# A change to a kernel

A Trainium2 kernel in Tile for eight cores. Each change is traced through the code before it is run; then its result is given, and at the end why.

## The inputs

From the reference program:

~~~python
D_MODEL = 1024
BATCH = 1
SEQ = 1024
DEPTH = 1
N_META = 16
D_MIX = D_MODEL
EPS = 1e-6
DIFF_HEADS = 4
DIFF_QK_DIM = 64
DIFF_V_DIM = 2 * DIFF_QK_DIM
DIFF_WIDTH = DIFF_HEADS * DIFF_V_DIM
ATTN_BLOCK = 128
REL_BUCKETS = 32
REL_MAX_DIST = 128
HGRN_HEADS = 4
HGRN_EXPAND = 128
HGRN_WIDTH = D_MIX - DIFF_WIDTH
HGRN_HEAD_V = HGRN_WIDTH // HGRN_HEADS
HGRN_KDIM = HGRN_HEADS * HGRN_EXPAND
HGRN_CHUNK = 16
COL_SIZES = [DIFF_HEADS * 2 * DIFF_QK_DIM,
             DIFF_HEADS * 2 * DIFF_QK_DIM,
             DIFF_WIDTH,
             HGRN_KDIM,
             HGRN_KDIM,
             HGRN_WIDTH,
             HGRN_WIDTH]
IN_COLS = sum(COL_SIZES)
SPLITS = [int(s) for s in np.cumsum(COL_SIZES)[:-1]]
D_FF = 2816
CONV_WIDTH = 3
kernel_name = "hymba_diffattn_hgrn2_convffn_layer"
_drawn_inputs = setup_float32
def setup_float32(seed: int = 0) -> dict:
    key = jax.random.key(0)
    ks = jax.random.split(key, 17)
    f32 = jnp.float32
    def nrm(k, shape, s):
        return jax.random.normal(k, shape, f32) * s
    def gain(k, shape):
        return 1.0 + 0.02 * jax.random.normal(k, shape, f32)
    return {
        "x": nrm(ks[0], (BATCH, SEQ, D_MODEL), 1.0),
        "meta_tokens": nrm(ks[1], (N_META, D_MODEL), 1.0),
        "rel_bias_table": nrm(ks[2], (REL_BUCKETS, DIFF_HEADS), 0.5),
        "hgrn_lb_logits": nrm(ks[3], (DEPTH + 1, HGRN_KDIM), 0.1),
        "ln_mix_pre": gain(ks[4], (DEPTH, D_MODEL)),
        "ln_mix_post": gain(ks[5], (DEPTH, D_MODEL)),
        "w_in": nrm(ks[6], (DEPTH, D_MODEL, IN_COLS), D_MODEL ** -0.5),
        "diff_lambda": nrm(ks[7], (DEPTH, 4, DIFF_QK_DIM), 0.1),
        "diff_subln": gain(ks[8], (DEPTH, DIFF_V_DIM)),
        "hgrn_gnorm": gain(ks[9], (DEPTH, HGRN_HEAD_V)),
        "w_out": nrm(ks[10], (DEPTH, D_MIX, D_MODEL), D_MIX ** -0.5),
        "ln_ffn_pre": gain(ks[11], (DEPTH, D_MODEL)),
        "ln_ffn_post": gain(ks[12], (DEPTH, D_MODEL)),
        "w_ffn_up": nrm(ks[13], (DEPTH, D_MODEL, 2 * D_FF), D_MODEL ** -0.5),
        "ffn_conv_w": nrm(ks[14], (DEPTH, CONV_WIDTH, 2 * D_FF), CONV_WIDTH ** -0.5),
        "ffn_conv_b": nrm(ks[15], (DEPTH, 2 * D_FF), 0.01),
        "w_ffn_down": nrm(ks[16], (DEPTH, D_FF, D_MODEL), D_FF ** -0.5),
    }
def setup_float32(seed=0):
    import zlib
    import numpy as np
    out = dict(_drawn_inputs(seed))
    spreads = {}
    factors = {'ln_mix_post': 3.299,
     'diff_subln': 4.154,
     'hgrn_gnorm': 5.17,
     'ln_ffn_pre': 3.39,
     'ln_ffn_post': 4.999,
     'ffn_conv_b': 6.939}
    for name, (base, spread) in spreads.items():
        noise = np.random.default_rng([zlib.crc32(name.encode()), seed]).standard_normal(out[name].shape)
        drawn = base * np.exp(spread * noise) if base else spread * noise
        out[name] = __import__('jax').numpy.asarray(drawn.astype(out[name].dtype))
    for name, factor in factors.items():
        out[name] = (out[name] * factor).astype(out[name].dtype)
    return out
def setup_inputs():
    return {k: jnp.asarray(v).astype(jnp.bfloat16) for k, v in setup_float32(0).items()}
~~~

## The kernel

This version passes the check below. Parts that the changes do not touch are left out, as marked.

~~~python
import math
import ml_dtypes
import numpy as np
import concourse.bass as bass
import concourse.tile as tile
from concourse import mybir
from concourse.replica_groups import get_cc_xor_peer_info
BF = mybir.dt.bfloat16
F32 = mybir.dt.float32
I16 = mybir.dt.int16
A = mybir.AluOpType
AF = mybir.ActivationFunctionType
AX = mybir.AxisListType
D = 1024
KT = 8
NM = 16
SEQ = 1024
L = NM + SEQ
FF = 2816
FS = 384
EPS = 1e-6
LAM_INIT = 0.2
CL = 40.0
GROUPS = [list(range(8))]
ORDER = """
hank wl pk:0 pl z1:0 z1:1 lower_bound2 z1a:0 z1a:1 lam2 rbo z2p:0 z2p:1 pq eka:0 z2:0 z3:0 z3a:0 z2:1 z2k:0 zqm z3:1 z3a:1 zq z2k:1 pi mg z4k:0 z4q:0 z3d rc z4k:1 kb:0 kb:1 z4q:1 ei em wl2 ekm pk:1 ekb:1 pg ekb:0 qd k2 k1 ro ekb:1 eka:1 rm:6:1 k3 eg rm:4:1 rm:6:0 z0 xoc k1 rm:6:1 rm:4:1 pv:0 rm:5:1 mm rm:6:0 rm:5:1 mm pt0 rm:5:0 eg sg rm:5:0 rm:4:0 pv:1 rm:7:1 pv:2 sg qb rm:4:0 rm:7:0 mh rm:7:1 pv:3 rm:7:0 pt0 rm:2:0 rm:0:0 mr:1 rm:2:0 mh pu mr:1 z0 ev rm:0:0 sc:0 vtt mq rm:3:0 chain:0 vtt mr:1 mq chain:1 sc:1 sp:1:2 rm:1:0 ms:1 sc:2 sp:1:2 rm:3:0 chain:2 rm:1:0 chain:3 k4 sp:1:1 sp:1:6 se vx sp:1:0 mr:0 ms:1 sg hb sc:3 sp:1:1 sp:1:6 po mr:0 sp:1:0 sp:1:5 mr:0 sp:1:4 sp:1:5 pvs:1 hb ms:0 vx sp:0:0 sp:1:4 sp:0:3 wsc:0 o1 o1 wsc:1 ms:0 sp:0:1 sp:0:0 sp:1:3 sp:0:2 o1 sp:0:3 sp:0:2 sp:0:1 sp:1:3 pvm:1:0 pvs:0 o2v o2 o2 pvm:0:0 pvm:0:1 pvm:0:2 pvm:0:3 sp:1:7 on:0:0 on:0:1 pvm:1:1 pvm:1:2 o3 pvm:1:3 pvm:1:4 sp:1:7 pvm:1:5 pvm:1:6 on:0:0 pvm:1:7 on:1:0 ht on:1:0 on:1:1 ot:0:1 ot:0:0 wm:1 ot:1:0 ht ot:0:0 ot:1:1 ot:0:1 wm:2 wh:0 ot:1:0 ot:1:1 sa wh:1
"""
def input_shard_spec():
    return {}
def _consts():
    ident = np.eye(128, dtype=np.float32).astype(ml_dtypes.bfloat16)
    anti = np.eye(128, dtype=np.float32)[::-1].copy().astype(ml_dtypes.bfloat16)
    d = np.arange(384) - 127
    n = np.maximum(d, 0)
    nf = np.maximum(n, 1).astype(np.float32)
    large = 16 + (np.log(nf / np.float32(16)) / np.float32(math.log(8)) * np.float32(16)).astype(np.int32)
    bucket = np.where(n < 16, n, np.minimum(large, 31))
    oneh = np.zeros((33, 384), np.float32)
    for x in range(384):
        if d[x] < 0:
            oneh[32, x] = -1e30
        else:
            oneh[bucket[x], x] += 1.0
            oneh[31, x] -= 1.0
    oneh = oneh.astype(ml_dtypes.bfloat16)
    leaf = np.triu(np.ones((128, 128), np.int16))
    core = np.zeros((8, 128, 4), np.float32)
    for c in range(8):
        core[c, :, 0] = float(c % 2 == 0)
        core[c, :, 1] = float(c % 2 == 1)
        core[c, :, 2] = float(c < 4)
        core[c, :, 3] = float(c >= 4)
    return ident, anti, oneh, leaf, core
def kernel(tc, ins, outs):
    nc = tc.nc
    V, S, P, T = nc.vector, nc.scalar, nc.gpsimd, nc.tensor
    ident_np, anti_np, oneh_np, leaf_np, core_np = _consts()
    c_ident = nc.inline_tensor(ident_np, name="c_ident")
    c_anti = nc.inline_tensor(anti_np, name="c_anti")
    c_oneh = nc.inline_tensor(oneh_np, name="c_oneh")
    c_leaf = nc.inline_tensor(leaf_np, name="c_leaf")
    c_core = nc.inline_tensor(core_np, name="c_core")
    ET = mybir.EngineType
    pid = nc.partition_id([ET.PE, ET.DVE, ET.Pool])
    head = pid // 2
    par = pid % 2
    fs0 = pid * 256 + pid * 3 // 4 * 128
    fsr = [2 * r + r * 3 // 4 for r in range(8)]
    own = par * 512 + NM
    oth = par * -512 + (NM + 512)
    x2 = ins["x"][0]
    w_in = ins["w_in"][0].rearrange("(k p) c -> p k c", p=128)
    wo_src = ins["w_out"][0].rearrange("(k p) c -> p k c", p=128)
    wu_src = ins["w_ffn_up"][0].rearrange("(k p) c -> p k c", p=128)
    wd_in = ins["w_ffn_down"][0]
    out2 = outs[0][0]
    with (
        tc.sbuf_pool(name="sb", bufs=1) as sb,
        tc.psum_pool(name="psb", bufs=1) as psb,
        tc.tile_pool(name="dr", bufs=1, space=bass.MemoryType.DRAM) as dr,
        tc.manual_schedule(),
    ):
        free = [1]
        def bank_free(*b):
            free[:0] = b
        def bank_take(*b):
            for i in b:
                free.remove(i)
        def bk(i, name):
            return psb.tile([128, 512], F32, name=name, tag=f"b{i}")
        def bkh(i, name):
            return psb.tile([128, 1024], BF, name=name, tag=f"b{i}")
        def nxt():
            b = free.pop(0)
            free.append(b)
            return b
        def ab(name):
            return bk(nxt(), name)
        def abh(name):
            return bkh(nxt(), name)
        def st(shape, dt, name):
            return pool[-1].tile(shape, dt, name=name)
        pool = [sb]
        rS = st([128, 8, 128], BF, "rS")
        rH = st([128, 8, 66], BF, "rH")
        rA = st([128, 8, 130], BF, "rA")
        KP = ((0, 1, 0), (1, 1, 0), (2, 2, 0), (4, 4, 0), (0, 4, 1), (4, 4, 1))
        KX = {(c, k0 + k): (i, k) for i, (k0, n, c) in enumerate(KP) for k in range(n)}
        rX = [st([128, 8, n, 64], BF, f"rX{i}") for i, (_, n, _) in enumerate(KP)]
        rG = [[st([128, 8, 64], BF, f"rG{j}{c}") for c in range(2)] for j in range(3)]
        rO = [st([128, 8, 512], BF, f"rO{j}") for j in range(2)]
        rR = st([128, 8, 128], BF, "rR")
        va_x = st([128, 8, 129], BF, "va_x")
        shared = [va_x[:], rR[:], rS[:], rH[:], rA[:], *[r[:] for r in rX], *[r[:] for q in rG for r in q], *[r[:] for r in rO]]
        ident = st([128, 128], BF, "ident")
        anti = st([128, 128], BF, "anti")
        oneh = st([33, 384], BF, "oneh")
        leaf = st([128, 128], I16, "leaf")
        core = st([128, 4], F32, "core")
        vec1 = st([8, 128], BF, "vec1")
        vec2 = st([4, 128], BF, "vec2")
        vec = st([48, 128], BF, "vec")
        tabx = st([33, 1], BF, "tabx")
        lamv = st([128, 4, 64], BF, "lamv")
        wo = st([128, KT, D], BF, "wo")
        wu = st([128, KT, 2 * FS], BF, "wu")
        xo = st([128, KT, 130], BF, "xo")
        phase_a = tc.sbuf_pool(name="pa", bufs=1)
        pool.append(phase_a.__enter__())
        xT = st([128, KT, L], BF, "xT")
        wf = st([128, KT, 128], BF, "wf")
        wq = st([128, KT, 128], BF, "wq")
        wi = st([128, KT, 128], BF, "wi")
        wg = st([128, KT, 128], BF, "wg")
        wqk = st([128, KT, 128], BF, "wqk")
        wv = st([128, KT, 128], BF, "wv")
        xm = st([16, D], BF, "xm")
        S.dma_start(out=vec1[:], in_=ins["ln_mix_pre"][0].rearrange("(k p) -> k p", p=128))
        S.dma_start(out=ident[:], in_=c_ident[:, :])
        S.dma_start(out=xm[:], in_=ins["meta_tokens"][:, :])
        S.preload_act_table_set("natural_log_exp_and_others")
        SY = nc.sync
        def ldx(k):
            SY.dma_start(out=xT[:, k, NM:L], in_=x2[:, k * 128:(k + 1) * 128], transpose=True)
        for k in range(KT):
            ldx(k)
        spid = SY.partition_id()
        shead = spid // 2
        sfs0 = spid * 256 + spid * 3 // 4 * 128
        for ks in (slice(0, 4), slice(4, 8)):
            SY.dma_start(out=wqk[:, ks, 0:64], in_=w_in[:, ks, bass.ds(spid * 64, 64)])
            SY.dma_start(out=wqk[:, ks, 64:128], in_=w_in[:, ks, bass.ds(512 + spid * 64, 64)])
        SY.dma_start(out=wq[:], in_=w_in[:, :, bass.ds(1536 + shead * 128, 128)])
        SY.dma_start(out=wi[:], in_=w_in[:, :, bass.ds(2560 + shead * 128, 128)])
        SY.dma_start(out=wv[:], in_=w_in[:, :, bass.ds(1024 + shead * 128, 128)])
        SY.dma_start(out=wg[:], in_=w_in[:, :, bass.ds(3072 + shead * 128, 128)])
        def ldp(out, src):
            P.dma_start(out=out, in_=src)
        TH = NM + 512
        onesr = st([128, TH], BF, "onesr")
        ones = sb.tile([128, 128], BF, name="ones")
        V.memset(ones[:], 1.0)
        V.memset(onesr[:], 1.0)
        V.memset(tabx[:], 1.0)
        V.memset(vec[:], 0.0)
        ldp(wf[:], w_in[:, :, bass.ds(2048 + head * 128, 128)])
        ldp(oneh[:], c_oneh[:, :])
        ldp(tabx[0:32, :], ins["rel_bias_table"][:, bass.ds(head, 1)])
        ldp(vec2[0:2, :], ins["hgrn_lb_logits"][:, bass.ds(head * 128, 128)])
        ldp(vec2[2:3, :], ins["hgrn_gnorm"][:, :])
        ldp(vec2[3:4, :], ins["diff_subln"][:, :])
        ldp(core[:], c_core[bass.ds(pid, 1), :, :].rearrange("a p c -> (a p) c"))
        ldp(lamv[:].rearrange("p a b -> p (a b)"), ins["diff_lambda"][0].rearrange("a b -> (a b)").partition_broadcast(128))
        onef = st([1, 1], BF, "onef")
        V.memset(onef[:], 1.0)
        epsc = sb.tile([128, 1], F32, name="epsc")
        V.memset(epsc[:], EPS)
        Ab = st([128, 4, 128], BF, "Ab")
        warm = bk(0, "warm")
        for i in range(4):
            T.matmul(warm[:], ones[:], onesr[:, 0:512], start=True, stop=True)
        Am = st([16, 16], BF, "Am")
        stH = st([128, 8, 66], BF, "stH")
        stA = st([128, 8, 130], BF, "stA")
        qT = st([128, L], BF, "qT")
        kT = st([128, L], BF, "kT")
        va_m = st([16, 129], BF, "va_m")
        vown = st([128, 4, 129], BF, "vown")
        rn = st([128, 1], F32, "rn")
        rno = st([128, 4], F32, "rno")
        mxp = st([128, 3, 8], F32, "mxp")
        V.memset(Am[:], 0.0)
        V.memset(va_m[:], 1.0)
        V.memset(mxp[:], -3e38)
        V.memset(rn[:], 0.0)
        P.memset(qT[64:128, :], 0.0)
        P.memset(kT[64:128, :], 0.0)
        P.memset(kT[64:65, :], 1.0)
        V.memset(vown[:, :, 128:129], 1.0)
        with tc.collective(replica_groups=GROUPS, shared_outs=shared, sems=22) as cc:
            sems = list(cc.sems)
            def send_ag(dst, src, pat="R p f -> S p R f"):
                s = sems.pop()
                cc.remote_dma_broadcast_einops(dst, src, remote_sem=s, repeat=pat)
                cc.wait_inc(s, 16, acquire=[dst])
            def send_aa(dst, src):
                s = sems.pop()
                cc.remote_dma_broadcast_einops(dst, src, remote_sem=s, rearrange="R p S f -> S p R f")
                cc.wait_inc(s, 16, acquire=[dst])
            X = {}
            vt1 = sb.tile([128, 8], F32, name="vt1")
            pv = bkh(4, "pv")
            T.transpose(pv[:, 0:8], vec1[:, :], ident[0:8, 0:8])
            V.tensor_copy(vt1[:], pv[:, 0:8])
            for k in range(KT):
                T.transpose(pv[:, 16 + k * 16:16 + (k + 1) * 16], xm[:, k * 128:(k + 1) * 128], ident[0:16, 0:16])
            V.tensor_copy(xT[:, :, 0:NM], pv[:, 16:144].rearrange("p (k t) -> p k t", t=16))
            vt2 = sb.tile([128, 4], F32, name="vt2")
            lbt = st([128, 4], F32, "lbt")
            lb = lbt[:, 2:3]
            def lower_bound():
                pv2 = X["pv2"]
                V.tensor_copy(vt2[:], pv2[:, 0:4])
                V.tensor_tensor(lbt[:, 0:1], vt2[:, 1:2], vt2[:, 0:1], A.subtract)
                V.tensor_scalar(lbt[:, 0:1], lbt[:, 0:1], CL, -CL, A.min, A.max)
            def lower_bound2():
                S.activation(lbt[:, 1:2], lbt[:, 0:1], AF.Exp)
                S.activation(ls[:, 2:4], ls[:, 0:2], AF.Exp)
                V.tensor_scalar(lbt[:, 1:2], lbt[:, 1:2], 1.0, None, A.add)
                V.reciprocal(lbt[:, 2:3], lbt[:, 1:2])
                V.tensor_tensor(lbt[:, 3:4], lbt[:, 2:3], core[:, 0:1], A.mult)
# ... lines 232 to 234 left out
            def lam():
                lv = lamv[:].rearrange("p (a b) c -> p a b c", b=2)
                V.tensor_tensor(lt[:], lv[:, :, 0, :], lv[:, :, 1, :], A.mult)
                V.tensor_reduce(ls[:, 0:2], lt[:], axis=AX.X, op=A.add)
            def lam2():
                V.tensor_tensor(ls[:, 4:5], ls[:, 3:4], ls[:, 2:3], A.subtract)
                V.tensor_scalar(ls[:, 4:5], ls[:, 4:5], -LAM_INIT, None, A.add)
                V.scalar_tensor_tensor(fm[:], ls[:, 4:5], core[:, 1:2], core[:, 0:1], A.mult, A.add)
# ... lines 243 to 248 left out
            for k in range(KT):
                sq = pool[-1].tile([128, L], BF, name="sq", tag="sq", bufs=3)
# ... lines 251 to 304 left out
            G = st([128, TH], F32, "G")
# ... lines 306 to 308 left out
            EQ = st([128, TH], BF, "EQ")
            EK = st([128, TH], BF, "EK")
# ... lines 311 to 314 left out
            QX = st([128, 16, 4, 32], BF, "QX")
# ... lines 316 to 342 left out
            vt = sb.tile([128, 48], F32, name="vt")
            sub8 = sb.tile([128, 1], F32, name="sub8")
            pt = {}
            def tp():
                return pool[-1].tile([128, 128], F32, name="Tp", tag="Tp", bufs=5)
            def proj_own(dst, w):
                for k in range(KT):
                    T.matmul(dst[:], w[:, k, :], xg[:, k, bass.ds(own, 512)], start=k == 0, stop=k == KT - 1)
            def meta(w, m0):
                for k in range(KT):
                    T.matmul(mb[:, m0:m0 + 16], w[:, k, :], xg[:, k, 0:NM], start=k == 0, stop=k == KT - 1,
                             skip_group_check=True)
            def pl():
                T.matmul(psq[1][:], ones[:], sq7[:, 0:512], start=False, stop=True)
            def mg():
                meta(wqk, 64)
                meta(wg, 48)
                for w, c0 in ((wi, 96), (wv, 224)):
                    for k in range(KT):
                        T.matmul(mb[0:16, c0:c0 + 128], xg[:, k, 0:NM], w[:, k, :], start=k == 0, stop=k == KT - 1,
                                 skip_group_check=True)
                T.matmul(mb[0:16, 80:81], rb[:, 0:16], onef[:], start=True, stop=True, skip_group_check=True)
                for b in range(4):
                    T.matmul(mb[:, 81 + b:82 + b], rb[:, NM + b * 128:NM + (b + 1) * 128], onef[:], start=True, stop=True,
                             skip_group_check=True)
            HS = (slice(0, NM + 256), slice(NM + 256, TH))
            HX = (slice(NM, NM + 256), slice(NM + 256, TH))
            def z1(h):
                a, x = HS[h], HX[h]
                V.tensor_tensor(zf[:, x], pf[:, h * 256:h * 256 + 256], rown[:, x], A.mult)
                if h == 0:
                    V.tensor_tensor(zf[:, 0:NM], mb[:, 16:32], rown[:, 0:NM], A.mult)
                V.tensor_scalar(zf[:, a], zf[:, a], -CL, None, A.max)
            def z1a(h):
                a, x = HS[h], HX[h]
                S.activation(ef[:, a], zf[:, a], AF.Exp, scale=-1.0)
                S.activation(l1[:, x], ef[:, x], AF.Ln, bias=1.0)
                S.activation(lf[:, x], ef[:, x], AF.Ln, bias=1.0, scale=lb)
                if h == 0:
                    S.activation(l1[:, 0:NM], ef[:, 0:NM], AF.Ln, bias=1.0, scale=core[:, 0:1])
                    S.activation(lf[:, 0:NM], ef[:, 0:NM], AF.Ln, bias=1.0, scale=lbt[:, 3:4])
            def z2(h):
                a = HS[h]
                V.tensor_tensor_scan(G[:, a], lf[:, a], l1[:, a], 0.0 if h == 0 else G[:, NM + 255:NM + 256], A.add, A.subtract)
            def z2p(h):
                a = HS[h]
                P.tensor_tensor(kk[:, a], lf[:, a], l1[:, a], A.subtract)
            def z2k(h):
                a = HS[h]
                S.activation(kk[:, a], kk[:, a], AF.Exp)
                S.activation(kk[:, a], kk[:, a], AF.Identity, bias=-1.0)
            def z3(h):
                a, x = HS[h], HX[h]
                V.tensor_tensor(Dl[:, x].rearrange("p (c t) -> p c t", t=32), Gc[:, 8 * h:8 * h + 8, :],
                                Gc[:, 8 * h:8 * h + 8, 15:16].to_broadcast([128, 8, 32]), A.subtract)
                if h == 0:
                    V.tensor_scalar(Dl[:, 0:NM], G[:, 0:NM], G[:, 7:8], None, A.subtract)
            def z3a(h):
                a = HS[h]
                S.activation(EK[:, a], Dl[:, a], AF.Exp, scale=-1.0)
                S.activation(EQ[:, a], Dl[:, a], AF.Exp)
            def hank():
                pbk = X["pbk"]
                vrow = st([1, 384], BF, "vrow")
                V.tensor_copy(vrow[:], pbk[0:1, 0:384])
                vdr = dr.tile([1, 384], BF, name="vdr")
                P.dma_start(out=vdr[:], in_=vrow[:])
                va_ = vdr[:]
                SY.dma_start(out=hk[:], in_=bass.AP(tensor=va_.tensor, offset=va_.offset, ap=[[1, 128], [1, 256]]))
            def wl():
                for k in range(0, KT, 2):
                    k_ = (k + 4) % 8
# ... lines 415 to 424 left out
            Gm = Gc[:, :, 15]
            def z3d():
                Gb = Gc[:, :, 15].rearrange("p (b j) -> p b j", j=4)
                V.tensor_tensor(P5[:, 0, :].rearrange("p (b j) -> p b j", j=4), Gb[:, :, 3:4].to_broadcast([128, 4, 4]), Gb, A.subtract)
                V.tensor_scalar(P5[:, 1, 0:4], Gm[:, 0:4], G[:, 7:8], None, A.subtract)
                V.tensor_tensor(P5[:, 1, 4:16].rearrange("p (b j) -> p b j", j=4), Gb[:, 1:4, :],
                                Gb[:, 0:3, 3:4].to_broadcast([128, 3, 4]), A.subtract)
                V.tensor_tensor(dend[:], G[:, TH - 1:TH], Gm[:, 15:16], A.subtract)
                for d in range(1, 4):
                    P.tensor_tensor(P5[:, 1 + d, d:16], Gm[:, d:16], Gm[:, 0:16 - d], A.subtract)
                S.activation(P5[:, 0:2, :], P5[:, 0:2, :], AF.Exp)
                S.activation(dend[:], dend[:], AF.Exp)
                S.activation(P5[:, 2:5, :], P5[:, 2:5, :], AF.Exp)
            def kb(h):
                cs = slice(8 * h, 8 * h + 8)
                V.tensor_tensor(klB[:, h * 256:h * 256 + 256].rearrange("p (c t) -> p c t", t=32),
                                kl[:, NM + h * 256:NM + h * 256 + 256].rearrange("p (c t) -> p c t", t=32),
                                P5[:, 0, cs].unsqueeze(2).to_broadcast([128, 8, 32]), A.mult)
            def qd():
                for d in range(1, 4):
                    f = P5[:, 1 + d, :].rearrange("p (b j) -> p b j", j=4)[:, :, d:4].unsqueeze(3).to_broadcast([128, 4, 4 - d, 32])
                    P.tensor_tensor(QXb[:, :, 0:4 - d, d, :], QXb[:, :, d:4, 0, :], f, A.mult)
            def qb():
                P.tensor_tensor(qB[:].rearrange("p (c t) -> p c t", t=32), QX[:, :, 0, :],
                                P5[:, 1, :].unsqueeze(2).to_broadcast([128, 16, 32]), A.mult)
            def ro():
                S.activation(roth[:], psq[1][:], AF.Ln, bias=epsc[:], scale=1.0 / D)
                S.activation(roth[:], roth[:], AF.Exp, scale=-0.5)
            def rbo():
                P.tensor_copy(rb[:, 0:TH], rown[0:1, :])
            def pq():
                X["pq"] = bk(4, "pq")
                proj_own(X["pq"], wq)
                meta(wq, 32)
            def zq():
                sc = -(128.0 ** -0.5)
                V.scalar_tensor_tensor(qh[:, NM:TH], X["pq"][:], sc, rown[:, NM:TH], A.mult, A.mult)
            def zqm():
                V.scalar_tensor_tensor(qh[:, 0:NM], mb[:, 32:48], -(128.0 ** -0.5), rown[:, 0:NM], A.mult, A.mult)
            def z4k(h):
                a = HS[h]
                V.scalar_tensor_tensor(kl[:, a], EK[:, a], 1e30, kk[:, a], A.min, A.mult)
            def z4q(h):
                x = HX[h]
                V.scalar_tensor_tensor(QX[:, 8 * h:8 * h + 8, 0, :], EQ[:, x].rearrange("p (c t) -> p c t", t=32), 1e30,
                                       qh[:, x].rearrange("p (c t) -> p c t", t=32), A.min, A.mult)
                if h == 0:
                    V.scalar_tensor_tensor(qlm[:], EQ[:, 0:NM], 1e30, qh[:, 0:NM], A.min, A.mult)
            def z0():
                S.activation(E0[:], G[:, NM:TH], AF.Exp)
                yield
                P.tensor_tensor(q0[:], qh[:, NM:TH], E0[:], A.mult)
            def pi():
                X["pi"] = bk(6, "pi")
                for b in range(4):
                    for k in range(KT):
                        T.matmul(X["pi"][:, b * 128:(b + 1) * 128], xg[:, k, bass.ds(par * 512 + (NM + b * 128), 128)],
                                 wi[:, k, :], start=k == 0, stop=k == KT - 1)
            def em():
                S.activation(va_m[:, 0:128], mb[0:16, 224:352], AF.Copy, scale=rn[0:16, 0:1])
                S.copy(zg[:, 0:NM], mb[:, 48:64])
            def wl2():
                for h_ in range(2):
                    SY.dma_start(out=wu[:, :, h_ * FS:(h_ + 1) * FS], in_=wu_src[:, :, bass.ds(sfs0 + h_ * FF, FS)])
            def ei():
                S.activation(vm[:], mb[0:16, 96:224], AF.Copy, scale=rn[0:16, 0:1])
                for b in range(4):
                    S.activation(vh[:, b, :], X["pi"][:, b * 128:(b + 1) * 128], AF.Copy, scale=rno[:, b:b + 1])
            def pg():
                X["pg"] = bk(7, "pg")
                proj_own(X["pg"], wg)
            def eg():
                S.copy(zg[:, NM:TH], X["pg"][:])
                bank_free(7)
                yield
                P.tensor_tensor(zg[:], zg[:], rown[:], A.mult)
            def sg():
                V.tensor_scalar(zc[:], zg[:], -CL, None, A.max)
                yield
                S.activation(zc[:], zc[:], AF.Exp, scale=-1.0)
                S.activation(zc[:], zc[:], AF.Ln, bias=1.0)
                S.activation(zc[:], zc[:], AF.Exp, scale=-1.0)
                yield
                P.tensor_tensor(zg[:], zg[:], zc[:], A.mult)
            def k1():
                pk = bkh(3, "pk")
                for b in range(4):
                    T.transpose(pk[:, b * 128:(b + 1) * 128], klB[:, b * 128:(b + 1) * 128], ident[:])
                T.transpose(pk[0:16, 512:640], kl[:, 0:NM], ident[:])
                yield
                V.tensor_copy(klT[:], pk[:, 0:512].rearrange("p (b c) -> p b c", c=128))
                V.tensor_copy(klm[:], pk[0:16, 512:640])
            def k2():
                pa = X["pa"] = bk(4, "pa")
                T.matmul(pa[:], zer[:], xg[:, 0, 0:512], start=True, stop=False, skip_group_check=True)
                for c in range(16):
                    b, j = c // 4, c % 4
                    T.matmul(pa[j * 32:(j + 1) * 32, c * 32:(b + 1) * 128], kl[:, NM + c * 32:NM + c * 32 + 32],
                             QX[:, c, 0:4 - j, :].rearrange("p d t -> p (d t)"), start=False, stop=c == 15, skip_group_check=True)
            def k3():
                V.copy_predicated(Ab[:], leaf[:].unsqueeze(1).to_broadcast([128, 4, 128]),
                                  X["pa"][:].rearrange("p (b t) -> p b t", t=128))
                bank_free(4)
            def k4():
                V.copy_predicated(Am[:], leaf[0:16, 0:16], X["pam"][0:16, 128:144])
            def pt0():
                X["pam"] = bk(6, "pam")
                T.matmul(X["pam"][0:16, 128:144], kl[:, 0:NM], qlm[:], start=True, stop=True)
                T.matmul(X["pam"][:, 256:384], klm[:], vm[:], start=True, stop=True)
                yield
                X["Tp", 0] = tp()
                V.tensor_copy(X["Tp", 0][:], X["pam"][:, 256:384])
            def pu():
                X["pu"] = bk(5, "pu")
                for b in range(4):
                    T.matmul(X["pu"][:, b * 128:(b + 1) * 128], klT[:, b, :], vh[:, b, :], start=True, stop=True)
            def chain(b):
                Tn = X["Tp", b + 1] = tp()
                V.scalar_tensor_tensor(Tn[:], X["Tp", b][:], P5[:, 1, 4 * b + 3:4 * b + 4], X["pu"][:, b * 128:(b + 1) * 128], A.mult, A.add)
            def sc(b):
                S.copy(Sc[:, b, :], X["Tp", b][:])
            def se():
                V.tensor_scalar(Se[:], X["Tp", 4][:], dend[:], None, A.mult)
                send_ag(rS[:], Se[:])
            def po():
                po, pom = X["po"], X["pom"] = bk(5, "po"), bk(6, "pom")
                T.matmul(pom[:, 0:16], vm[:], Am[:], start=True, stop=True)
                for b in range(4):
                    T.matmul(po[:, b * 128:(b + 1) * 128], vh[:, b, :], Ab[:, b, :], start=b == 0, stop=False, skip_group_check=True)
                    T.matmul(po[:, b * 128:(b + 1) * 128], Sc[:, b, :], qB[:, b * 128:(b + 1) * 128],
                             start=False, stop=False, skip_group_check=True)
            def o1():
                po, pom = X["po"], X["pom"]
                V.tensor_scalar(S0[:], rS[:, bass.ds(head * 2, 1), :].rearrange("p a c -> p (a c)"), core[:, 1:2], None, A.mult)
                yield
                T.matmul(po[:], S0[:], q0[:], start=False, stop=True, skip_group_check=True)
                yield
                S.activation(osq[:, 0:NM], pom[:, 0:NM], AF.Square)
                S.activation(osq[:, NM:TH], po[:], AF.Square)
            def o2():
                pom = X["pom"]
                pn = ab("pn")
                T.matmul(pom[:, 16:32], ones[:], osq[:, 0:NM], start=True, stop=True)
                T.matmul(pn[:], ones[:], osq[:, NM:TH], start=True, stop=True)
                yield
                S.activation(rh[:, 0:NM], pom[:, 16:32], AF.Ln, bias=epsc[:], scale=1.0 / 128)
                S.activation(rh[:, NM:TH], pn[:], AF.Ln, bias=epsc[:], scale=1.0 / 128)
                S.activation(rh[:], rh[:], AF.Exp, scale=-0.5)
            def o2v():
                gn = vt2[:, 2:3]
                V.scalar_tensor_tensor(zg[:, 14:16], X["pom"][:, 14:16], gn, zg[:, 14:16], A.mult, A.mult)
                V.scalar_tensor_tensor(zg[:, NM:TH], X["po"][:], gn, zg[:, NM:TH], A.mult, A.mult)
            def o3():
                V.tensor_tensor(stH[:, :, 0:2], zg[:, 14:16].unsqueeze(1).to_broadcast([128, 8, 2]),
                                rh[:, 14:16].unsqueeze(1).to_broadcast([128, 8, 2]), A.mult)
                V.tensor_tensor(stH[:, :, bass.ds(par * -2 + 2, 64)], zg[:, NM:TH].rearrange("p (b t) -> p b t", t=64),
                                rh[:, NM:TH].rearrange("p (b t) -> p b t", t=64), A.mult)
                send_aa(rH[:], stH[:])
            def xc(b):
                return slice(NM + b * 128, NM + (b + 1) * 128)
            def pk(i):
                X["pqk", i] = bk(i, "pqk")
                for k in range(KT):
                    T.matmul(X["pqk", i][:], wqk[:, k, :], xg[:, k, bass.ds((own, oth)[i], 512)],
                             start=k == 0, stop=k == KT - 1)
            def rc():
                V.tensor_copy(rno[:], mb[:, 81:85])
                V.tensor_copy(rn[0:16, 0:1], mb[0:16, 80:81])
            def eka(i):
                r_ = rown[:, NM:TH] if i == 0 else roth[:]
                V.scalar_tensor_tensor(qT[0:64, bass.ds((own, oth)[i], 512)], X["pqk", i][0:64, :], 0.125, r_[0:64, :], A.mult, A.mult)
            def ekb(i):
                r_ = rown[:, NM:TH] if i == 0 else roth[:]
                if i:
                    S.copy(tk[64:128, 0:512], X["pqk", i][64:128, :])
                    yield
                    P.tensor_tensor(kT[0:64, bass.ds(oth, 512)], tk[64:128, 0:512], r_[64:128, :], A.mult)
                    return
                V.tensor_tensor(kT[0:64, bass.ds((own, oth)[i], 512)], X["pqk", i][64:128, :], r_[64:128, :], A.mult)
            def ekm():
                V.scalar_tensor_tensor(qT[0:64, 0:NM], mb[0:64, 64:80], 0.125, rown[0:64, 0:NM], A.mult, A.mult)
                V.tensor_tensor(kT[0:64, 0:NM], mb[64:128, 64:80], rown[64:128, 0:NM], A.mult)
            def pv(b4):
                if b4 == 0:
                    X["pvx"] = bk(0, "pvx")
                for k in range(KT):
                    T.matmul(X["pvx"][:, b4 * 128:(b4 + 1) * 128], xg[:, k, bass.ds(par * 512 + (NM + b4 * 128), 128)], wv[:, k, :],
                             start=k == 0, stop=k == KT - 1)
            def ev():
                for b in range(4):
                    S.activation(vown[:, b, 0:128], X["pvx"][:, b * 128:(b + 1) * 128], AF.Copy, scale=rno[:, b:b + 1])
                bank_free(0)
            def vx():
                sem = sems.pop()
                V.tensor_copy(va_x[:, bass.ds(par * 4, 4), :], vown[:])
                yield
                for arm in tc.SwitchCoreId([mybir.EngineType.Pool], n=128):
                    c4 = 4 * (arm.logical % 2)
                    peer = get_cc_xor_peer_info(arm.logical, 1, node_id_4=arm.node_id_4)
                    frm = get_cc_xor_peer_info(arm.logical ^ 1, 1, node_id_4=arm.node_id_4)
                    cc.remote_dma(va_x[:, c4:c4 + 4, :], vown[:], remote_sem=sem, pid=peer.peer_pid,
                                  routing_id=peer.peer_routing_id, dma_engine_mask=peer.peer_dma_mask)
                    cc.wait_inc(sem, bin(frm.peer_dma_mask).count("1"), acquire=[va_x[:, 4 - c4:8 - c4, :]])
            def mm():
                psm = ab("psm")
                for j in range(8):
                    T.matmul(psm[:, j * 16:(j + 1) * 16], qT[:, xc(j)], kT[:, 0:NM], start=True, stop=j > 0)
                    if j == 0:
                        T.matmul(psm[:, 0:16], hk[:, 128:256], anti[:, 112:128], start=False, stop=True)
                T.matmul(psm[0:2, 256:272], qT[:, 14:16], kT[:, 0:NM], start=True, stop=False)
                T.matmul(psm[0:2, 256:272], hk[:, 14:16], anti[:, 0:16], start=False, stop=True)
                yield
                V.tensor_reduce(mxp[:, 2, :], psm[:, 0:128].rearrange("p (j t) -> p j t", t=16), axis=AX.X, op=A.max)
                V.tensor_reduce(mxh[:], psm[0:2, 256:272], axis=AX.X, op=A.max)
                V.tensor_scalar(negh[:], mxh[:], -1.0, None, A.mult)
            def rm(j, pc):
                n = min(4, j + 1 - pc * 4) * 128
                sn = ab("sn")
                T.matmul(sn[:, 0:n], qT[:, xc(j)], kT[:, NM + pc * 512:NM + pc * 512 + n], start=True, stop=False, skip_group_check=True)
                if pc == j // 4:
                    o = (j % 4) * 128
                    T.matmul(sn[:, o:o + 128], hk[:, 0:128], anti[:], start=False, stop=j % 4 == 0, skip_group_check=True)
                if j > 0 and pc == (j - 1) // 4:
                    o = ((j - 1) % 4) * 128
                    T.matmul(sn[:, o:o + 128], hk[:, 128:256], anti[:], start=False, stop=True, skip_group_check=True)
                yield
                V.tensor_reduce(mxp[:, pc, j:j + 1], sn[:, 0:n], axis=AX.X, op=A.max)
            def mr(hf):
                hs = slice(hf * 4, hf * 4 + 4)
                V.tensor_tensor(mxp[:, 0, hs], mxp[:, 0, hs], mxp[:, 2, hs], A.max)
                if hf:
                    V.tensor_tensor(mxp[:, 0, hs], mxp[:, 0, hs], mxp[:, 1, hs], A.max)
                V.tensor_scalar(negm[:, hs], mxp[:, 0, hs], -1.0, None, A.mult)
                yield
                pmr = ab("pmr")
                for j4 in range(4):
                    T.matmul(pmr[0:1, j4 * 128:(j4 + 1) * 128], negm[:, hf * 4 + j4:hf * 4 + j4 + 1], ident[:], start=True, stop=True)
                yield
                S.copy(qT[64:65, NM + hf * 512:NM + (hf + 1) * 512], pmr[0:1, :])
            def mh():
                pmh = ab("pmh")
                T.matmul(pmh[0:1, 0:2], negh[:], ident[0:2, 0:2], start=True, stop=True)
                yield
                S.copy(qT[64:65, 14:16], pmh[0:1, 0:2])
            def scores(hf, kb, dst):
                jb = max(kb, 4 * hf)
                n = (4 * hf + 4 - jb) * 128
                T.matmul(dst[:, 0:n], kT[:, xc(kb)], qT[:, NM + jb * 128:NM + jb * 128 + n], start=True, stop=False, skip_group_check=True)
                if kb >= 4 * hf:
                    T.matmul(dst[:, 0:128], anti[:], hk[:, 0:128], start=False, stop=False, skip_group_check=True)
                if jb <= kb + 1 < 4 * hf + 4:
                    o = (kb + 1 - jb) * 128
                    T.matmul(dst[:, o:o + 128], anti[:], hk[:, 128:256], start=False, stop=True, skip_group_check=True)
                yield
                p_ = st([128, n], BF, f"pt{hf}_{kb}")
                S.activation(p_[:], dst[:, 0:n], AF.Exp)
                pt[hf, kb] = (p_, jb)
            def ms(hf):
                q0c = NM + hf * 512
                pst = ab("pst")
                T.matmul(pst[0:16, 0:512], kT[:, 0:NM], qT[:, q0c:q0c + 512], start=True, stop=hf == 1, skip_group_check=True)
                if hf == 0:
                    T.matmul(pst[0:16, 0:128], anti[:, 112:128], hk[:, 128:256], start=False, stop=True, skip_group_check=True)
                yield
                S.activation(ptm[:, 2 + hf * 512:2 + (hf + 1) * 512], pst[0:16, 0:512], AF.Exp)
            def mq():
                pst = ab("pst")
                T.matmul(pst[0:16, 0:2], kT[:, 0:NM], qT[:, 14:16], start=True, stop=False)
                T.matmul(pst[0:16, 0:2], anti[:, 0:16], hk[:, 14:16], start=False, stop=True)
                yield
                S.activation(ptm[:, 0:2], pst[0:16, 0:2], AF.Exp)
            def sp(hf, kb):
                return scores(hf, kb, ab("st_"))
            def pvs(hf):
                if hf == 0:
                    bank_take(0, 4)
                for g in range(2):
                    X["ob", hf, g] = bk(((0, 4), (2, 3))[hf][g], "ob")
                for j in range(4 * hf, 4 * hf + 4):
                    o = X["ob", hf, (j // 2) % 2][:, (j % 2) * 129:(j % 2) * 129 + 129]
                    T.matmul(o, ptm[:, 2 + j * 128:2 + (j + 1) * 128], va_m[:], start=j % 2 == 0, stop=False, skip_group_check=True)
            def pvm(hf, kb):
                for j in range(max(kb, 4 * hf), 4 * hf + 4):
                    o = X["ob", hf, (j // 2) % 2][:, (j % 2) * 129:(j % 2) * 129 + 129]
                    p_, jb = pt[hf, kb]
                    T.matmul(o, p_[:, (j - jb) * 128:(j - jb + 1) * 128], va_x[:, kb, :], start=False, stop=kb == j,
                             skip_group_check=True)
            def on(hf, g):
                obv = X["ob", hf, g][:, 0:258].rearrange("p (b c) -> p b c", c=129)
                j0 = 4 * hf + 2 * g
# ... lines 715 to 722 left out
                if hf == 0:
                    bank_free((0, 4)[g])
            def ot(hf, g):
                ptr = abh("ptr")
                for j2 in range(2):
                    T.transpose(ptr[:, j2 * 128:(j2 + 1) * 128], oT[:, 4 * hf + 2 * g + j2, :], ident[:])
                yield
                dst = stA[:, 4 * g:4 * g + 4, 2 + 64 * hf:66 + 64 * hf]
                src = ptr[:, 0:256].rearrange("p (b t) -> p b t", t=64)
                if g == 0:
                    S.activation(dst, src, AF.Copy, scale=fm[:])
                else:
                    V.tensor_scalar(dst, src, fm[:], None, A.mult)
            def hb():
                obh = ab("obh")
                T.matmul(obh[0:2, 0:129], ptm[:, 0:2], va_m[:], start=True, stop=True)
                yield
                V.reciprocal(li[0:2, 8:9], obh[0:2, 128:129])
                V.tensor_scalar(ohh[:], obh[0:2, 0:128], li[0:2, 8:9], None, A.mult)
            def ht():
                ptr = abh("ptr")
                T.transpose(ptr[:, 0:2], ohh[:], ident[0:2, 0:2])
                yield
                V.tensor_scalar(stA[:, :, 0:2], ptr[:, 0:2].unsqueeze(1).to_broadcast([128, 8, 2]), fm[:], None, A.mult)
            def sa():
                send_aa(rA[:], stA[:])
            def vtt():
                pvb = abh("pvb")
                T.transpose(pvb[:, 0:48], vec[:, :], ident[0:48, 0:48])
                yield
                V.tensor_copy(vt[:], pvb[:, 0:48])
                V.tensor_scalar(sub8[:], vt2[:, 3:4], 1.0 - LAM_INIT, None, A.mult)
            def wsc(h):
                for k in range(4 * h, 4 * h + 4):
                    V.tensor_scalar(wu[:, k, :], wu[:, k, :], vt[:, 8 + k:9 + k], None, A.mult)
            def wm(n):
                w_ = ab("wm")
                for _ in range(n):
                    T.matmul(w_[:], ones[:], wo[:, 4, 0:512], start=True, stop=True)
            def xoc():
                P.tensor_copy(xo[:, :, 0:2], xT[:, :, NM - 2:NM])
                for c in range(2):
                    P.tensor_copy(xo[:, :, 2 + 64 * c:66 + 64 * c], xT[:, :, bass.ds(pid * 64 + (NM + 512 * c), 64)])
            rHf = rH[:].rearrange("p a t -> p (a t)")
            def pmx_sl(i):
                return X["pmx"][i // 3][:, (i % 3) * 130:(i % 3) * 130 + 130]
            def wh(h):
                if h == 0:
                    bank_take(4)
                    X["pmx"] = [bk(2 + i, "pmx") for i in range(3)]
                for i in range(8):
                    T.matmul(pmx_sl(i), wo[:, 4 + h, i * 128:(i + 1) * 128],
                             rHf[:, 132 * h:132 * h + 130],
                             start=h == 0 and i % 3 == 0, stop=False, skip_group_check=True)
# ... lines 777 to 790 left out
            def load_wd(j, lo=0, hi=8):
                for r in rs_[j]:
                    if not lo <= r < hi:
                        continue
                    q = (fsr[r] + j) * 128
                    SY.dma_start(out=wd[j][:, r, :], in_=wd_in[q:q + 128, :])
# ... lines 797 to 803 left out
            for g in range(2):
# ... lines 805 to 808 left out
                T.matmul(pd[:, 0:260], ones[:], ods[:, gs, :], start=True, stop=True)
                wh(2 + g)
                S.activation(rd[:, gs, :], pd[:, 0:260].rearrange("p (a t) -> p a t", t=130), AF.Ln,
                             bias=epsc[:], scale=1.0 / 128)
# ... lines 813 to 834 left out
            def colnorm(src, name, dt, bank):
                pn_ = bk(bank, name)
                n = src.shape[1]
                for i in range(n):
                    T.matmul(pn_[:, 0:130], ones[:], src[:, i, :], start=i == 0, stop=i == n - 1)
                r_ = st([128, 130], F32, name + "r")
                S.activation(r_[:], pn_[:, 0:130], AF.Ln, bias=epsc[:], scale=1.0 / D)
                ro = st([128, 130], dt, name + "o")
                S.activation(ro[:], r_[:], AF.Exp, scale=-0.5)
                return ro
            r1 = colnorm(msq, "n1", BF, 0)
            def mt(t):
                j, up = t // 2, t % 2
                return up * FS + j * 128, 128
# ... lines 849 to 861 left out
            def wm2(n):
                for _ in range(n):
                    T.matmul(warm[:], ones[:], wo[:, 4, 0:512], start=True, stop=True)
            phl = bk(7, "phl")
            uu = [st([128, 2 + SEQ], BF, f"u{t}") for t in range(6)]
            def hln(k):
                for t in range(6):
                    o = mt(t)[0]
                    T.matmul(phl[:, 2 * t:2 * t + 2], wu[:, k, o:o + 128], h2[:, k, 0:2],
                             start=k == 0 and t == 0, stop=k == 7, skip_group_check=True)
# ... lines 872 to 878 left out
            def hT(q0):
                for q in range(q0, q0 + 4):
                    T.transpose(ph[:, q * 128:(q + 1) * 128], h2[:, q, 2:130], ident[:])
# ... lines 882 to 890 left out
            def mid():
                r2 = colnorm(hs[:, 0:1, :], "n2", BF, 4)
                hln(5)
                hln(6)
                hln(7)
                for t in range(6):
                    V.tensor_tensor(uu[t][:, 0:2], phl[:, 2 * t:2 * t + 2], r2[:, 0:2], A.mult)
                send_ag(rR[:], r2[:, 2:130])
                S.preload_act_table_set("gelu_apprx_tanh_and_others")
                for j in range(3):
                    V.tensor_copy(wd[j][0:1, 5 if j == 0 else 1, 0:1], r2[0:1, 0:1])
                    load_wd(j, 5 if j == 0 else 0)
            def conv_cols(t):
                j, up = t // 2, t % 2
                b0 = 16 + 12 * up + j
                return [vt[:, b0 + 3 * i:b0 + 3 * i + 1] for i in range(3)], vt[:, b0 + 9:b0 + 10]
            def rhs(k, c):
                i, q = KX[c, k]
                return rX[i][:, :, q, :]
# ... lines 910 to 916 left out
            def up_mm(ts, c):
                for t in ts:
                    pus[t, c] = bk(ubank[t], "pu")
                for k in range(KT):
                    for t in ts:
                        o, n = mt(t)
                        T.matmul(pus[t, c][0:n, :], wu[:, k, o:o + n], rhs(k, c), start=k == 0, stop=k == KT - 1)
                    if c == 0 and ts[0] == 0 and k == 1:
                        mid()
            def up_a(t, c):
                j, up = t // 2, t % 2
                o, n = mt(t)
                tap, b_ = conv_cols(t)
                pu = pus[t, c]
                b0 = 2 + c * 512
                us = uu[t][0:n, b0:b0 + 512].rearrange("p (r f) -> p r f", f=64)
                rr = rR[0:n, :, 64 * c:64 + 64 * c]
                if c == 1 and t > 3:
                    V.tensor_tensor(us, pu[0:n, :].rearrange("p (r f) -> p r f", f=64), rr, A.mult)
                else:
                    S.activation(uu[t][0:n, b0:b0 + 512], pu[0:n, :], AF.Copy)
                    P.tensor_tensor(us, us, rr, A.mult)
            def up_b(t, c):
                j, up = t // 2, t % 2
                o, n = mt(t)
                tap, b_ = conv_cols(t)
                u = uu[t]
                b0 = 2 + c * 512
                ac = pool[-1].tile([128, 512], F32, name="ac", tag="ac", bufs=3)
                S.activation(ac[0:n, :], u[0:n, b0:b0 + 512], AF.Identity, bias=b_, scale=tap[2])
                cv = pus[t, c, 0] = pool[-1].tile([128, 512], BF, name="cv", tag="cv", bufs=3)
                V.scalar_tensor_tensor(ac[0:n, :], u[0:n, b0 - 1:b0 + 511], tap[1], ac[0:n, :], A.mult, A.add)
                V.scalar_tensor_tensor(cv[0:n, :], u[0:n, b0 - 2:b0 + 510], tap[0], ac[0:n, :], A.mult, A.add)
            def up_c(t, c):
                j = t // 2
                if t % 2:
                    V.tensor_tensor(stG[j][c][:].rearrange("p a t -> p (a t)"), pus[t, c, 0][:, :],
                                    gel[j][:, c * 512:(c + 1) * 512], A.mult)
            def up_d(t, c):
                j = t // 2
                if t % 2:
                    send_aa(rG[j][c][:], stG[j][c][:])
                else:
                    S.activation(gel[j][:, c * 512:(c + 1) * 512], pus[t, c, 0][:, :], AF.Gelu_apprx_tanh)
            groups = [([0, 1, 2, 3], 0), ([4, 5], 0)] + [([t], 1) for t in range(6)]
            late = []
            def advance(nxt_):
                late.insert(0, nxt_)
                if nxt_:
                    up_a(*nxt_)
                if len(late) > 2 and late[2]:
                    up_c(*late[2])
                if len(late) > 1 and late[1]:
                    up_b(*late[1])
                if len(late) > 2 and late[2]:
                    up_d(*late[2])
# ... lines 973 to 985 left out
            PB = (((0, 4), (4, 4)), ((0, 4), (4, 3), (7, 1)))
            def pyi(c, i):
                return max(q for q in range(len(PB[c])) if PB[c][q][0] <= i)
# ... lines 989 to 1003 left out
            def squares(c, *qs):
                for q in qs:
                    i0, n = PB[c][q]
                    is_ = slice(i0, i0 + n)
                    y = py[c][q][:, 0:64 * n].rearrange("p (i t) -> p i t", t=64)
                    S.activation(ysq[c][:, is_, :], y, AF.Square)
                    V.tensor_tensor(yg[c][:, is_, :], y, vt[:, 40 + i0:40 + i0 + n].unsqueeze(2).to_broadcast([128, n, 64]), A.mult)
            ysb = {}
            def ysm_(c, *qs):
                if c not in ysb:
                    ysb[c] = bk(3, "ys")
                pr = slice(64 * c, 64 * c + 64)
                for q in qs:
                    T.matmul(ysb[c][pr, 0:1], ysq[c][:, q, :], ones[:, 0:1], start=q == 0, stop=q == 7)
# ... lines 1018 to 1062 left out
~~~

## The check

Each version is built for the chip and then run in the instruction-level simulator with its race detector on. The run must end, and the outputs must be finite and agree with the reference within bounds. A version can fail by a data race, a semaphore race, a deadlock, NaN or inf, wrong values, a read of memory that it has not written, or a refusal by the build. The simulator fills memory that was never written with NaN and refuses most reads of bytes that still belong to an earlier tile. Tile gives a tile its slot at its first write; tiles of one tag take their slots in the order in which the code first writes them, while other ready work may be reordered; a deadlock over slots is found when the kernel is built.

## Change 1, to the kernel above

~~~diff
--- before.py
+++ after.py
@@ -23,7 +23,7 @@
 CL = 40.0
 GROUPS = [list(range(8))]
 ORDER = """
-hank wl pk:0 pl z1:0 z1:1 lower_bound2 z1a:0 z1a:1 lam2 rbo z2p:0 z2p:1 pq eka:0 z2:0 z3:0 z3a:0 z2:1 z2k:0 zqm z3:1 z3a:1 zq z2k:1 pi mg z4k:0 z4q:0 z3d rc z4k:1 kb:0 kb:1 z4q:1 ei em wl2 ekm pk:1 ekb:1 pg ekb:0 qd k2 k1 ro ekb:1 eka:1 rm:6:1 k3 eg rm:4:1 rm:6:0 z0 xoc k1 rm:6:1 rm:4:1 pv:0 rm:5:1 mm rm:6:0 rm:5:1 mm pt0 rm:5:0 eg sg rm:5:0 rm:4:0 pv:1 rm:7:1 pv:2 sg qb rm:4:0 rm:7:0 mh rm:7:1 pv:3 rm:7:0 pt0 rm:2:0 rm:0:0 mr:1 rm:2:0 mh pu mr:1 z0 ev rm:0:0 sc:0 vtt mq rm:3:0 chain:0 vtt mr:1 mq chain:1 sc:1 sp:1:2 rm:1:0 ms:1 sc:2 sp:1:2 rm:3:0 chain:2 rm:1:0 chain:3 k4 sp:1:1 sp:1:6 se vx sp:1:0 mr:0 ms:1 sg hb sc:3 sp:1:1 sp:1:6 po mr:0 sp:1:0 sp:1:5 mr:0 sp:1:4 sp:1:5 pvs:1 hb ms:0 vx sp:0:0 sp:1:4 sp:0:3 wsc:0 o1 o1 wsc:1 ms:0 sp:0:1 sp:0:0 sp:1:3 sp:0:2 o1 sp:0:3 sp:0:2 sp:0:1 sp:1:3 pvm:1:0 pvs:0 o2v o2 o2 pvm:0:0 pvm:0:1 pvm:0:2 pvm:0:3 sp:1:7 on:0:0 on:0:1 pvm:1:1 pvm:1:2 o3 pvm:1:3 pvm:1:4 sp:1:7 pvm:1:5 pvm:1:6 on:0:0 pvm:1:7 on:1:0 ht on:1:0 on:1:1 ot:0:1 ot:0:0 wm:1 ot:1:0 ht ot:0:0 ot:1:1 ot:0:1 wm:2 wh:0 ot:1:0 ot:1:1 sa wh:1
+hank wl pk:0 pl z1:0 z1:1 lower_bound2 z1a:0 z1a:1 lam2 rbo z2p:0 z2p:1 pq eka:0 z2:0 z3:0 z3a:0 z2:1 z2k:0 zqm z3:1 z3a:1 zq z2k:1 pi mg z4k:0 z4q:0 z3d rc z4k:1 kb:0 kb:1 z4q:1 ei em wl2 ekm pk:1 pg ekb:0 qd k2 k1 ro ekb:1 ekb:1 eka:1 rm:6:1 k3 eg rm:4:1 rm:6:0 z0 xoc k1 rm:6:1 rm:4:1 pv:0 rm:5:1 mm rm:6:0 rm:5:1 mm pt0 rm:5:0 eg sg rm:5:0 rm:4:0 pv:1 rm:7:1 pv:2 sg qb rm:4:0 rm:7:0 mh rm:7:1 pv:3 rm:7:0 pt0 rm:2:0 rm:0:0 mr:1 rm:2:0 mh pu mr:1 z0 ev rm:0:0 sc:0 vtt mq rm:3:0 chain:0 vtt mr:1 mq chain:1 sc:1 sp:1:2 rm:1:0 ms:1 sc:2 sp:1:2 rm:3:0 chain:2 rm:1:0 chain:3 k4 sp:1:1 sp:1:6 se vx sp:1:0 mr:0 ms:1 sg hb sc:3 sp:1:1 sp:1:6 po mr:0 sp:1:0 sp:1:5 mr:0 sp:1:4 sp:1:5 pvs:1 hb ms:0 vx sp:0:0 sp:1:4 sp:0:3 wsc:0 o1 o1 wsc:1 ms:0 sp:0:1 sp:1:3 sp:0:2 o1 sp:0:3 sp:0:2 sp:0:1 sp:0:0 sp:1:3 pvm:1:0 pvs:0 o2v o2 o2 pvm:0:0 pvm:0:1 pvm:0:2 pvm:0:3 sp:1:7 on:0:0 on:0:1 pvm:1:1 pvm:1:2 o3 pvm:1:3 pvm:1:4 sp:1:7 pvm:1:5 pvm:1:6 on:0:0 pvm:1:7 on:1:0 ht on:1:0 on:1:1 ot:0:1 ot:0:0 wm:1 ot:1:0 ht ot:0:0 ot:1:1 ot:0:1 wm:2 wh:0 ot:1:0 ot:1:1 sa wh:1
 """
 def input_shard_spec():
     return {}
~~~

### Trace

1. The hunk edits only ORDER, at two places.
 - (a) The first `ekb:1` token leaves its place after `pk:1`. Both steps of `ekb:1` now stand together after `ro`. Touched: `pqk` tile 1 (bank 1), `tk`, `roth`, `kT`.
 - (b) The second `sp:0:0` token leaves its place between `sp:0:1` and `sp:1:3`. It now stands after the second `sp:0:1`. Touched: the `st_` tile of that score, tile `pt0_0`, and the rotating bank list `free`. Token counts are unchanged.

2. Place (a): does the later copy lose its source? The first step is `S.copy(tk[64:128, 0:512], X["pqk", i][64:128, :])`. Its source is bank 1, written by `pk:1`. Between `pk:1` and the new place stand `pg` (bank 7), `ekb:0` (`pqk` 0), `qd` (no PSUM), `k2` (bank 4), `k1` (bank 3, first step) and `ro` (reads `psq[1]`). None takes bank 1. `eka:1` follows and still reads bank 1, and the first `ab` call, `rm:6:1`, comes after it. The tile is live throughout.

3. Place (a), second half: `P.tensor_tensor(kT[0:64, ...], tk[64:128, 0:512], r_[64:128, :], A.mult)` reads `tk` after the copy and `roth` after `ro`, both earlier in the order. It has no PSUM operand, so GpSimd may run it. The declaration of `tk` is left out; its write and read are now adjacent, which narrows its use. The first reader of that half of `kT` is an `rm`, later. This place closes.

4. Place (b): which bank holds `sp:0:0`? `sp` returns `scores(hf, kb, ab("st_"))`, so the bank is drawn at the first token. `nxt` pops the front and appends it. Starting from `free = [1]`, by hand:
 - `rm:6:1` takes 1; `k3` gives [4,1]; `eg` gives [7,4,1]; `rm:4:1` takes 7, `rm:6:0` 4, `rm:5:1` 1, `mm` 7, `rm:5:0` 4, `rm:4:0` 1, `rm:7:1` 7, `rm:7:0` 4, `mh` 1, `rm:2:0` 7, `rm:0:0` 4, `mr:1` 1.
 - `ev` prepends 0: [0,7,4,1]. `vtt` 0, `mq` 7, `rm:3:0` 4, `sp:1:2` 1, `rm:1:0` 0, `ms:1` 7, `sp:1:1` 4, `sp:1:6` 1, `sp:1:0` 0, `hb` 7, `mr:0` 4, `sp:1:5` 1, `sp:1:4` 0, `ms:0` 7.
 - `sp:0:0` takes 4; free is [1,0,7,4]. `sp:0:3` takes 1, `sp:0:1` 0, `sp:1:3` 7, `sp:0:2` 4.

5. Is the count trustworthy, given left-out lines? With it, every bank in the old order is, up to the first `sp:0:2`, read out before its next taker; for example, `mh` reads bank 1 out before `mr:1` takes it, and the second `ms:0` comes before `sp:1:3` on bank 7. `pvs(0)` then finds both 0 and 4 in the list for `bank_take(0, 4)`. The count fits.

6. What does the move do to bank 4? Old order: exp of `sp:0:0`, then `sp:1:3`, then the matmul of `sp:0:2` into bank 4. New order: `sp:0:1 sp:1:3 sp:0:2 o1 sp:0:3 sp:0:2 sp:0:1 sp:0:0`. The matmul of `sp:0:2` starts a new tile of tag `b4`, in a pool with `bufs=1`, while `S.activation(p_[:], dst[:, 0:n], AF.Exp)` of `sp:0:0` is still to come.

7. Can the slot be released? The release of the old `st_` tile depends on all its accessors, the exp included. On ScalarE the new order puts exps `sp:0:3`, `sp:0:2`, `sp:0:1`, `sp:0:0`. Exp `sp:0:2` needs its matmul; that matmul needs slot `b4`; the slot needs exp `sp:0:0`, which stands behind exp `sp:0:2`. The Trainium skill's PSUM page states that ScalarE's queue is strict FIFO, so the later exp cannot pass. The circle closes.

8. Could reordering break it? Exp `sp:0:0` is otherwise ready, and a free scheduler could lift it forward. The code opens `tc.manual_schedule()`, under which the written order is the schedule, so a lift is not to be expected.

9. Remaining: `pvs:0` takes 0 and 4 after the exps of `sp:0:1`, `sp:0:2` and `sp:0:0`. `pt[0, 0]` is set before `pvm:0:0` uses it. Neither place fails.

10. Weighing: place (a) is harmless. Place (b) asks for bank 4 before its previous tile's only reader is issued, on every run of the order, so a slot deadlock found when the kernel is built is the forecast. The remaining doubt is whether the builder moves the exp ahead.

Verdict before the run: it deadlocks (chance of passing: 5 in 100).

### Result

The version deadlocked.

~~~text
concourse.bass_interp.DeadlockException: Deadlock detected!
Tile st__1117 (needed by I-1118, InstMatmult from kernel.py::672) is waiting for a slot of tag 'b4' of pool 'psb' (bufs=1); all of that tag's slots are held by st__1090.
If the tiles on a line above must be live at the same time, raise bufs= for their tag or give some of them another tag.
Core 0, ins I-1119, InstMatmult from kernel.py::674 deadlocked waiting for instruction I-1118, InstMatmult from kernel.py::672 to start in instruction I-1119
Core 0, ins I-1120, InstMatmult from kernel.py::677 deadlocked waiting for instruction I-1119, InstMatmult from kernel.py::674 to start in instruction I-1120
Core 0, ins I-1120, InstMatmult from kernel.py::677 deadlocked waiting for instruction I-1118, InstMatmult from kernel.py::672 to start in instruction I-1120
Core 0, ins I-1126, InstActivation from kernel.py::680 deadlocked waiting for instruction I-1118, InstMatmult from kernel.py::672 to complete in instruction I-1126
Core 0, ins I-1126, InstActivation from kernel.py::680 deadlocked waiting for instruction I-1120, InstMatmult from kernel.py::677 to complete in instruction I-1126
Core 0, ins I-1126, InstActivation from kernel.py::680 deadlocked waiting for instruction I-1119, InstMatmult from kernel.py::674 to complete in instruction I-1126
Core 0, ins I-1128, InstActivation from kernel.py::680 deadlocked waiting for instruction I-1126, InstActivation from kernel.py::680 to start in instruction I-1128
Core 0, ins I-1130, InstActivation from kernel.py::680 deadlocked waiting for instruction I-1128, InstActivation from kernel.py::680 to start in instruction I-1130
Core 0, ins I-1133, InstMatmult from kernel.py::710 deadlocked waiting for instruction I-112
~~~

## Trying a fix

Steps 6 and 7 found it: `st__1117` is the tile of `sp:0:2`, `st__1090` that of `sp:0:0`; I-1118 to I-1120 are the blocked matmuls, I-1126 their exp. The second `sp:0:0` must precede the first `sp:0:2`; the place after `sp:1:3` still delays it.

~~~diff
--- before.py
+++ after.py
@@ -24,5 +24,5 @@
 GROUPS = [list(range(8))]
 ORDER = """
-hank wl pk:0 pl z1:0 z1:1 lower_bound2 z1a:0 z1a:1 lam2 rbo z2p:0 z2p:1 pq eka:0 z2:0 z3:0 z3a:0 z2:1 z2k:0 zqm z3:1 z3a:1 zq z2k:1 pi mg z4k:0 z4q:0 z3d rc z4k:1 kb:0 kb:1 z4q:1 ei em wl2 ekm pk:1 pg ekb:0 qd k2 k1 ro ekb:1 ekb:1 eka:1 rm:6:1 k3 eg rm:4:1 rm:6:0 z0 xoc k1 rm:6:1 rm:4:1 pv:0 rm:5:1 mm rm:6:0 rm:5:1 mm pt0 rm:5:0 eg sg rm:5:0 rm:4:0 pv:1 rm:7:1 pv:2 sg qb rm:4:0 rm:7:0 mh rm:7:1 pv:3 rm:7:0 pt0 rm:2:0 rm:0:0 mr:1 rm:2:0 mh pu mr:1 z0 ev rm:0:0 sc:0 vtt mq rm:3:0 chain:0 vtt mr:1 mq chain:1 sc:1 sp:1:2 rm:1:0 ms:1 sc:2 sp:1:2 rm:3:0 chain:2 rm:1:0 chain:3 k4 sp:1:1 sp:1:6 se vx sp:1:0 mr:0 ms:1 sg hb sc:3 sp:1:1 sp:1:6 po mr:0 sp:1:0 sp:1:5 mr:0 sp:1:4 sp:1:5 pvs:1 hb ms:0 vx sp:0:0 sp:1:4 sp:0:3 wsc:0 o1 o1 wsc:1 ms:0 sp:0:1 sp:1:3 sp:0:2 o1 sp:0:3 sp:0:2 sp:0:1 sp:0:0 sp:1:3 pvm:1:0 pvs:0 o2v o2 o2 pvm:0:0 pvm:0:1 pvm:0:2 pvm:0:3 sp:1:7 on:0:0 on:0:1 pvm:1:1 pvm:1:2 o3 pvm:1:3 pvm:1:4 sp:1:7 pvm:1:5 pvm:1:6 on:0:0 pvm:1:7 on:1:0 ht on:1:0 on:1:1 ot:0:1 ot:0:0 wm:1 ot:1:0 ht ot:0:0 ot:1:1 ot:0:1 wm:2 wh:0 ot:1:0 ot:1:1 sa wh:1
+hank wl pk:0 pl z1:0 z1:1 lower_bound2 z1a:0 z1a:1 lam2 rbo z2p:0 z2p:1 pq eka:0 z2:0 z3:0 z3a:0 z2:1 z2k:0 zqm z3:1 z3a:1 zq z2k:1 pi mg z4k:0 z4q:0 z3d rc z4k:1 kb:0 kb:1 z4q:1 ei em wl2 ekm pk:1 pg ekb:0 qd k2 k1 ro ekb:1 ekb:1 eka:1 rm:6:1 k3 eg rm:4:1 rm:6:0 z0 xoc k1 rm:6:1 rm:4:1 pv:0 rm:5:1 mm rm:6:0 rm:5:1 mm pt0 rm:5:0 eg sg rm:5:0 rm:4:0 pv:1 rm:7:1 pv:2 sg qb rm:4:0 rm:7:0 mh rm:7:1 pv:3 rm:7:0 pt0 rm:2:0 rm:0:0 mr:1 rm:2:0 mh pu mr:1 z0 ev rm:0:0 sc:0 vtt mq rm:3:0 chain:0 vtt mr:1 mq chain:1 sc:1 sp:1:2 rm:1:0 ms:1 sc:2 sp:1:2 rm:3:0 chain:2 rm:1:0 chain:3 k4 sp:1:1 sp:1:6 se vx sp:1:0 mr:0 ms:1 sg hb sc:3 sp:1:1 sp:1:6 po mr:0 sp:1:0 sp:1:5 mr:0 sp:1:4 sp:1:5 pvs:1 hb ms:0 vx sp:0:0 sp:1:4 sp:0:3 wsc:0 o1 o1 wsc:1 ms:0 sp:0:1 sp:1:3 sp:0:0 sp:0:2 o1 sp:0:3 sp:0:2 sp:0:1 sp:1:3 pvm:1:0 pvs:0 o2v o2 o2 pvm:0:0 pvm:0:1 pvm:0:2 pvm:0:3 sp:1:7 on:0:0 on:0:1 pvm:1:1 pvm:1:2 o3 pvm:1:3 pvm:1:4 sp:1:7 pvm:1:5 pvm:1:6 on:0:0 pvm:1:7 on:1:0 ht on:1:0 on:1:1 ot:0:1 ot:0:0 wm:1 ot:1:0 ht ot:0:0 ot:1:1 ot:0:1 wm:2 wh:0 ot:1:0 ot:1:1 sa wh:1
 """
 def input_shard_spec():
~~~

The exp of `sp:0:0` now stands before the matmul of `sp:0:2`, so bank 4 can be released first. The first `sp:1:3` takes bank 7, already read by `ms:0`, so it needs nothing from `sp:0:0`. Token counts and bank draws stay the same. The moved `ekb:1` remains; the left-out declaration of `tk` is the small remaining risk, since a second fault there could have been hidden. Chance of passing: 94 in 100.

The patched version passed the check.

The deadlock is gone: the patch cures it, though it was not run on a chip. "still delays it" is false on the engines: the first `sp:1:3` issues only matmuls, so ScalarE's order around that exp is the one before the change. On the engines the patch thus takes place (b) back and keeps only place (a). "must precede the first `sp:0:2`" is stronger than step 7 supports: its circle is already open once the exp stands ahead of the second `sp:0:2`, a place that was not run.

## Why change 1 failed

The rule comes from `bufs=1` and the in-order ScalarE queue, with the written order kept under `tc.manual_schedule()`: a late release then deadlocks when the old tile's last reader is queued behind an instruction that depends on the next tile, which waits for that slot. Before the change the second `sp:0:0` stood ahead of both tokens of `sp:0:2`, so the exp that frees bank 4 waited for nothing that needed the next tile of bank 4.

On a chip. The build stops while the instructions are being ordered, so no program exists and nothing reaches a chip.

The trace in hindsight. The forecast was right. Step 7 decided it: it names the slot, the matmul and the FIFO of exps. One entry of step 1 is false: the moved second token of `sp:0:0` makes `pt0_0`, runs the exp and sets `pt[0, 0]`, but does not touch `free`, since the bank is drawn at the first token, as step 4 says. The bank count of step 4 holds for the deciding draws: both `sp:0:0` and `sp:0:2` get bank 4. Step 10's summary, "asks for bank 4 before its previous tile's only reader is issued", is a weaker ground than step 7, because a draw that comes early closes a circle only if the reader waits behind it. Step 8 guessed at `tc.manual_schedule()`, whose workings are not printed; the result settles that the exp was not lifted. Place (a) of steps 2 and 3 stands in the patched version, which passes, so it was harmless to this check.

To carry over. When a token of a hand-written order moves later and it is the last read of a `bufs=1` PSUM tile, find the next draw of that bank and check whether the moved read now follows, on its own in-order engine, an instruction that depends on that draw. A draw before the read is not by itself such a circle.
